# A change to a kernel

A Trainium2 kernel in Tile. Each change is traced through the code before it is run; then its result is given, and at the end why.

## The inputs

From the reference program:

~~~python
D_MODEL = 1024
BATCH = 1
SEQ = 256
DEPTH = 2
N_MIXERS = 4
GROUP_WIDTH = D_MODEL // N_MIXERS
HEADS = 4
HEAD_DIM = GROUP_WIDTH // HEADS
CONV_WIDTH = 3
SGU_CHUNK = 128
GLA_KEY_DIM = HEAD_DIM // 2
GLA_GATE_RANK = 16
GLA_GATE_NORMALIZER = 16.0
LA_CHUNK = 16
D_FF = 2816
N_EXPERTS = 8
TOP_K = 2
D_FF_EXPERT = 3584
N_MOD = 6
N_DENSE_LAYERS = (DEPTH + 1) // 2
N_MOE_LAYERS = DEPTH // 2
EPS = 1e-6
PROJ_SIZES = (
    GROUP_WIDTH, GROUP_WIDTH, GROUP_WIDTH,
    GROUP_WIDTH, GROUP_WIDTH,
    HEADS * GLA_KEY_DIM, HEADS * GLA_KEY_DIM, GROUP_WIDTH,
    GLA_GATE_RANK, GROUP_WIDTH,
    GROUP_WIDTH, GROUP_WIDTH, GROUP_WIDTH, GROUP_WIDTH,
)
IN_PROJ_WIDTH = sum(PROJ_SIZES)
N_HEADS = 16
HEAD_DIM_2 = D_MODEL // N_HEADS
HD = N_HEADS * HEAD_DIM_2
ROT_DIM = HEAD_DIM_2 // 4
ROPE_THETA = 500000.0
Q_BLOCK = 128
N_KV_GROUPS = 2
HEADS_PER_GROUP = N_HEADS // N_KV_GROUPS
CMP_LEN = 32
CMP_STRIDE = 16
CMP_HIDDEN = 256
SLC_LEN = 64
SLC_TOPK = 16
WIN = 512
def setup_inputs(seed=0):
    out = dict(first_inputs(seed))
    for name, value in second_inputs(seed + 1).items():
        if name != "x":
            out[name + "_2"] = value
    return out
def setup_inputs(seed=0):
    import zlib
    import numpy as np
    out = dict(_drawn_inputs(seed))
    spreads = {}
    factors = {'norm_ffn_g': 3.015,
     'sgu_norm_g': 8.0,
     'sgu_b': 8.0,
     'gla_b_gate': 5.515,
     'gla_norm_g': 7.513,
     'hgrn_lower_bounds': 3.35,
     'hgrn_norm_g': 8.0,
     'a_norm_2': 4.768,
     'a_b_f_2': 2.891,
     'a_q_gain_2': 8.0,
     'a_k_gain_2': 7.142,
     'kv_norm_2': 8.0,
     'kc_pe_2': 22.148,
     'vc_pe_2': 63.003,
     'kc_gain_2': 8.0,
     'ks_gain_2': 8.0,
     'kw_gain_2': 8.0,
     'b_norm_2': 8.0,
     'b_b_gate_2': 46.884,
     'b_q_gain_2': 8.0,
     'f_norm_2': 2.698,
     'f_conv_b_2': 5.654}
    for name, (base, spread) in spreads.items():
        noise = np.random.default_rng([zlib.crc32(name.encode()), seed]).standard_normal(out[name].shape)
        drawn = base * np.exp(spread * noise) if base else spread * noise
        out[name] = jnp.asarray(drawn.astype(out[name].dtype))
    for name, factor in factors.items():
        out[name] = (out[name] * factor).astype(out[name].dtype)
    return out
~~~

## The kernel

This version passes the check below. Parts that the changes do not touch are left out, as marked.

~~~python
from contextlib import ExitStack, contextmanager
import numpy as np
import concourse.bass as bass
import concourse.tile as tile
from concourse import mybir
from concourse._compat import with_exitstack
FT = mybir.dt.float32
FR = mybir.dt.float32r
BF = mybir.dt.bfloat16
I32 = mybir.dt.int32
U32 = mybir.dt.uint32
AF = mybir.ActivationFunctionType
OP = mybir.AluOpType
AX = mybir.AxisListType
P = 128
T = 256
D = 1024
NE = 8
# ... lines 19 to 26 left out
def _ts1024(w):
    return w.reshape(-1, 2, P, D).transpose(0, 2, 1, 3).reshape(-1, P, 2048)
def _kcol(w):
    return w.reshape(-1, P, w.shape[1]).transpose(1, 0, 2)
class Cols:
    def __init__(self):
        self.at, self.parts, self.n, self.early = {}, [], 0, 0
# ... lines 34 to 38 left out
        self.at[name] = (self.n, a.shape[1])
        self.n += a.shape[1]
        self.parts.append(a)
    def array(self):
        return np.ascontiguousarray(np.concatenate(self.parts, 1).astype(np.float32, copy=False))
# ... lines 44 to 110 left out
SHAPES = {n: np.zeros(s, np.float32) for n, s in dict(
    c=(1, D), norm_mix_g=(2, D), norm_ffn_g=(2, D), b_ada=(2, 6 * D), conv_w=(2, 3, 256), gla_b_gate=(2, P),
    gla_norm_g=(2, 64), hgrn_norm_g=(2, 64), hgrn_lower_bounds=(2, 256), gla_w_gate=(2, 16, P), f_conv_b_2=(2, 5632), f_conv_w_2=(2, 3, 5632),
    final_norm_g=(D,), a_norm_2=(1, D), a_q_gain_2=(1, 64), a_k_gain_2=(1, 64), kc_gain_2=(64,), ks_gain_2=(64,), kw_gain_2=(64,), b_q_gain_2=(1, 64),
# ... lines 115 to 118 left out
def pack(a):
    a = {k: np.asarray(v) for k, v in a.items()}
    o = {"x": a["x"].reshape(T, D), "w_ada": a["w_ada"]}
# ... lines 122 to 136 left out
    o["kvg"] = a["kv_norm_2"].reshape(1, D)
# ... lines 138 to 140 left out
    for n in ("1", "3"):
        w = a["moe_w" + n][0].reshape(NE, 2, 4, P, 7, 512).transpose(0, 4, 1, 3, 2, 5)
        o["moe" + n] = w.reshape(NE, 14, P, 2048)
    o["moe2"] = a["moe_w2"][0].reshape(NE, 14, 2, P, D).transpose(0, 1, 3, 2, 4).reshape(NE, 14, P, 2048)
# ... lines 145 to 148 left out
    w = a["kv_w_2"].reshape(D, 6, P)
    o["kv_w"] = np.concatenate([_ws(w[:, 0:2].reshape(D, 256)), _ws(w[:, [2, 4]].reshape(D, 256)),
                                _ts256(w[:, [3, 5]].reshape(D, 256))])
# ... lines 152 to 155 left out
    o["b_in"] = _ws(w[:, :D].reshape(D, 2, 8, 64).transpose(0, 2, 1, 3).reshape(D, D))
    o["b_g"] = _kcol(w[:, D:])
    o["b_out"] = _ts1024(a["b_w_out_2"][0].reshape(2, 8, 64, D).transpose(1, 0, 2, 3).reshape(D, D))
# ... lines 159 to 163 left out
class Stream:
# ... lines 165 to 170 left out
        self.held = 0
        self.across, self.AHEAD, self.pinned = False, -1, 0
        self.lent, self.other, self.until = [], [], 0
# ... lines 174 to 192 left out
    def split_to(self, n, pool=False):
        n = min(n, self.SPLIT - self.pinned) - sum(self.across <= self.units[h // 2][1] for h in range(self.used, self.cut))
        while n > 0 and self.cut < 2 * len(self.units):
            u, h = divmod(self.cut, 2)
            if self.units[u][1]:
# ... lines 198 to 203 left out
                self.nc.scalar.copy(hi, src)
# ... lines 205 to 222 left out
        before, self.AHEAD = self.AHEAD, -1
# ... lines 224 to 243 left out
class Core:
# ... lines 245 to 255 left out
        self.psum = pool("psum", bufs=8, space=bass.MemoryType.PSUM)
# ... lines 257 to 264 left out
    def row(self, ap):
        self.names += 1
        t = self.mine.tile([P, D], FT, name=f"row{self.names}", tag="row", bufs=3)
# ... lines 268 to 271 left out
        ps = self.ps("warm")
# ... lines 273 to 275 left out
    def spread(self, row, cols):
        for c in range(2):
# ... lines 278 to 281 left out
            self.nc.scalar.copy(row[:, c * 512:(c + 1) * 512], ps)
    def ps(self, name="ps"):
        self.names += 1
        return self.psum.tile([P, 512], FT, name=f"{name}{self.names}", tag="ps")
    def w(self, shape, name, dtype=FT, bufs=1):
        self.names += 1
        n = 4 * int(np.prod(shape[1:]))
        tag = next(t for t in self.classes if t >= n)
        if self.own and tag == 4096:
            return self.own.pool.tile(shape, dtype, name=f"{name}_{self.names}", tag="own", bufs=5)
        return self.work.tile(shape, dtype, name=f"{name}_{self.names}", tag=f"c{tag}", bufs=self.classes[tag])
# ... lines 293 to 327 left out
    def split_into(self, hi, lo, src, hi_eng="v"):
        if hi_eng == "v":
            self.nc.vector.tensor_copy(hi, src)
        else:
            self.nc.scalar.copy(hi, src)
# ... lines 333 to 347 left out
    def rows(self):
        self.names += 1
        return (self.nrm.tile([P, 4], FT, name=f"st{self.names}", tag="st", bufs=4),
                self.nrm.tile([P, D], FT, name=f"xn{self.names}", tag="xn", bufs=2))
    def turn_rows(self, xn, c):
        ps = self.ps("tr").rearrange("p (k t) -> p k t", k=4)
# ... lines 354 to 356 left out
    def feat(self, tt, c, ps, gain, shift):
# ... lines 358 to 371 left out
        if not late:
            nc.scalar.copy(hi, tmp)
# ... lines 374 to 392 left out
    def summed(self, tt, row, n):
# ... lines 394 to 396 left out
        if n == 0:
            self.nc.vector.tensor_scalar(st[:, 2:3], st[:, 0:1], 1.0 / D, EPS, op0=OP.mult, op1=OP.add)
    def scaled(self, tt, row, then):
        st, xn = row
        self.rms(st[:, 3:4], st[:, 1:2], 1.0 / D, st[:, 2:3])
# ... lines 402 to 411 left out
        ps = [[self.turn_rows(xn, c) for c in range(2)] for _, xn in rows]
# ... lines 413 to 477 left out
        ps = self.ps("fu")
# ... lines 479 to 490 left out
        ps = [self.ps("tu"), self.ps("tu")]
# ... lines 492 to 507 left out
        ps = self.ps("nr")[:n, :T]
# ... lines 509 to 518 left out
    def setup(self):
        nc, a, keep = self.nc, self.a, self.keep
        self.kc, self.kv = constants(), vectors(SHAPES)
        self.x = keep.tile([P, 2, D], FT, name="x")
# ... lines 523 to 557 left out
    def ada(self, l, g):
        nc = self.nc
        ps = self.ps("ada")
# ... lines 561 to 572 left out
        nc.scalar.copy(row, ps)
# ... lines 574 to 585 left out
        if g > 0:
            v = 2 if g == 1 else 5
            j0 = 0 if g == 1 else 2
            gate = self.row(self.a["rows_b"][l:l + 1, v * D:(v + 1) * D])
# ... lines 590 to 625 left out
    def linear(self, q, scale, masks, k, la, v, gain, gated, out):
# ... lines 627 to 654 left out
        ps = self.ps("lt")
# ... lines 656 to 659 left out
        nc.scalar.copy(kut.rearrange("p a f -> p (a f)"), ps[:, :2 * nt * P])
        ps = [self.ps("lsc") for _ in range(hg)]
# ... lines 662 to 683 left out
        ps = [self.ps("lkv") for _ in range(4)]
# ... lines 685 to 695 left out
        for i in range(nt):
            for r in range(4):
# ... lines 698 to 701 left out
                else:
                    nc.scalar.copy(o, s)
            self.names += 1
            d = self.mine.tile([P, 64, 16], FT, name=f"ldec{self.names}", tag="row", bufs=3)
            nc.scalar.copy(d, dec[:, None, i * 16:(i + 1) * 16].to_broadcast([P, 64, 16]))
# ... lines 707 to 733 left out
    def mixers(self, l, fill):
# ... lines 735 to 741 left out
        def tok(ps, tag):
            t = self.w([P, 2, 256], tag)
            for tt in range(2):
                nc.scalar.copy(t[:, tt], ps[tt][:, :256])
            return t
        def whole(ps, tag):
            t = self.w([P, 2, T], tag)
            nc.scalar.copy(t, ps)
# ... lines 750 to 764 left out
        ps = unit()
# ... lines 766 to 777 left out
        ps = self.ps("la")
# ... lines 779 to 791 left out
        ps = self.tok_unit()
# ... lines 793 to 806 left out
        ps = self.ps("sgm").rearrange("p (a t) -> p a t", a=2)
# ... lines 808 to 820 left out
        ps = unit()
        v.tensor_tensor(z, ps, z, op=OP.mult)
# ... lines 823 to 830 left out
        ps = unit()
        v.tensor_tensor(cv, ps, cv, op=OP.mult)
# ... lines 833 to 918 left out
    def routing(self, l, n):
# ... lines 920 to 922 left out
        for cols, name in ((gain, "gr"), (shift, "sr")):
            rows.append(self.w([P, D], name))
            self.spread(rows[-1], cols)
        bias, weight = self.w([P, 8], "rb"), self.w([P, 8, 8], "rw")
        ps = self.ps("rb")[:, :8]
        for k in range(8):
            nc.tensor.matmul(ps, shift[:, k:k + 1].to_broadcast([P, P]), self.router[:, k], start=k == 0, stop=k == 7)
        nc.scalar.copy(bias, ps)
        nc.gpsimd.tensor_tensor(weight, self.router, gain[:, :, None].to_broadcast([P, 8, 8]), op=OP.mult)
        return rows, weight, bias
    def close_routed(self, acc, items, gate, mod, _):
# ... lines 934 to 937 left out
        hs = [[t.rearrange("p a b -> p (a b)")[:, tt * D:(tt + 1) * D] for tt in range(2)] for t in self.hT]
# ... lines 939 to 944 left out
        def turn(tt, n):
            ps = self.turn_rows(self.x[:, tt], n)
            t = self.nrm.tile([P, 4, P], FT, name=f"xt{tt}{n}", tag="tf", bufs=2)
            nc.scalar.copy(t, ps)
# ... lines 949 to 956 left out
        def split(tt, n):
            s = slice(n * 512, (n + 1) * 512)
            self.split_into(hs[0][tt][:, s], hs[1][tt][:, s], rows[tt][1][:, s], "s")
        def scaled(tt):
            st, xn = rows[tt]
            self.rms(st[:, 3:4], st[:, 1:2], 1.0 / D, st[:, 2:3])
# ... lines 963 to 966 left out
        for tt in range(2):
            st, xn = rows[tt]
            for n in range(2):
# ... lines 970 to 981 left out
                if n == 0:
                    v.tensor_scalar(st[:, 2:3], st[:, 0:1], 1.0 / D, EPS, op0=OP.mult, op1=OP.add)
# ... lines 984 to 1006 left out
        ps = self.ps("rank")
# ... lines 1008 to 1015 left out
        return hs, pl
# ... lines 1017 to 1031 left out
        ps = self.ps("all")
# ... lines 1033 to 1046 left out
    def turn_places(self, pl, i=0):
        pt = self.aside([P, T], "pt", FR, "tf")
        ps = self.ps("plt")
        for tt in range(2):
            self.nc.tensor.transpose(ps[:, tt * P:(tt + 1) * P], pl[:, tt, i].bitcast(FT), self.cc("ident"))
        self.nc.scalar.copy(pt, ps[:, :T])
        return pt
    def gather(self, pl, h):
        nc = self.nc
        n = pl.shape[2]
        out = [(self.w([P, 8, P], "xh", FR), self.w([P, 8, P], "xl", FR)) for _ in range(n)]
        for c in range(0, 8, 4 // n):
            ps = self.ps("ga").rearrange("p (k e t) -> p k e t", e=n, t=P)
            for k in range(4 // n):
                f = slice((c + k) * P, (c + k + 1) * P)
                for i in range(4):
                    tt, part = divmod(i, 2)
                    nc.tensor.matmul(ps[:, k], h[part][tt][:, f], pl[:, tt], start=i == 0, stop=i == 3)
            for e, (hi, lo) in enumerate(out):
                s = slice(c, c + 4 // n)
                self.split_into(hi[:, s], lo[:, s], ps[:, :, e], "s")
            yield out
    def chunk_mm(self, xg, half):
        ps = self.ps("h")
        for q in range(4):
            wh, wl = (t.rearrange("p (k c) -> p k c", k=2) for t in half())
            for k in range(2):
                j = 2 * q + k
                self.mm3(ps, (xg[0][:, j], xg[1][:, j]), (wh[:, k], wl[:, k]), j == 0, j == 7)
        return ps
    def chunk_gate(self, a, b):
        s = self.aside([P, 512], "es", FT, "xn")
        self.nc.scalar.activation(s, a, AF.Silu)
        self.nc.vector.tensor_tensor(s, b, s, op=OP.mult)
        return s
    def chunk_turn(self, s):
        ps = self.ps("et")
        for k in range(4):
            self.nc.tensor.transpose(ps[:, k * P:(k + 1) * P], s[:, k * P:(k + 1) * P], self.cc("ident"))
        hi, lo = self.w([P, 4, P], "egh", FR), self.w([P, 4, P], "egl", FR)
        f = lambda t: t.rearrange("p k t -> p (k t)")
        self.split_into(f(hi), f(lo), ps, "s")
        return hi, lo
    def chunk_down(self, y, g, half, first, last):
        for k in range(4):
            wh, wl = half()
            for n in range(2):
                self.chunk_step(y, g, (wh, wl), n, k, first, last)
    def chunk_step(self, y, g, w, n, k, first, last):
        s = slice(n * 512, (n + 1) * 512)
        self.mm3(y[n], (g[0][:, k], g[1][:, k]), (w[0][:, s], w[1][:, s]), first and k == 0, last and k == 3)
    def scatter(self, y, pt, comb):
        nc, v = self.nc, self.nc.vector
        hi, lo = self.w([P, D], "yh", FR), self.w([P, D], "yl", FR)
        def split(*halves):
            parts = [slice(n * 512, (n + 1) * 512) for n in halves]
            for n, s in zip(halves, parts):
                v.tensor_tensor(y[n], y[n], self.gate[1, 2][:, s], op=OP.mult)
            for n, s in zip(halves, parts):
                nc.scalar.copy(hi[:, s], y[n])
            for n, s in zip(halves, parts):
                v.tensor_tensor(lo[:, s], y[n], hi[:, s].bitcast(FT), op=OP.subtract)
        def move(tt, n):
            s = slice(n * 512, (n + 1) * 512)
            ps = self.ps("sc")
            for i, t in enumerate((hi, lo)):
                nc.tensor.matmul(ps, pt[:, tt * P:(tt + 1) * P], t[:, s], start=i == 0, stop=i == 1)
            x = self.x[:, tt, s]
            v.scalar_tensor_tensor(x, ps, comb[tt], x, op0=OP.mult, op1=OP.add)
        return split, move
    def experts(self, hs, pl, late, done):
        nc = self.nc
        comb = lambda e: [self.comb[:, tt, e:e + 1] for tt in range(2)]
        half = self.s.half
        self.s.ahead(2)
        *_, xgs = self.gather(pl, hs)
        pt = None
        prev = y = nxt = None
        moves = []
        def finish():
            nonlocal y, moves
            e, c, g, p = prev
            if c == 0:
                y = [self.ps("y"), self.ps("y")]
# ... lines 1131 to 1135 stand in the diff
        for e in range(NE):
            xg = xgs[e % 2]
            for c in range(7):
                a = self.chunk_mm(xg, half)
                for move, *m in moves:
                    move(*m)
                moves = []
                if pt is None:
                    pt = self.turn_places(pl)
                    self.weights()
                if prev:
                    prev = (prev[0], prev[1], self.chunk_turn(prev[2]), prev[3])
                b = self.chunk_mm(xg, half)
                s = self.chunk_gate(a, b)
                if prev:
                    finish()
                if e < NE - 1 and e % 2:
                    if c == 2:
                        npl = self.places(self.ranks(e + 1) + self.ranks(e + 2))
                    if c == 3:
                        nxt = self.gather(npl, hs)
                    if c > 2:
                        ready = next(nxt)
# ... lines 1159 to 1166 stand in the diff
                pt = npt
                if e % 2:
                    xgs, pl = ready, npl
        g = self.chunk_turn(prev[2])
        self.exp_ln()
        w = self.s.halves(4)
        split, move = self.scatter(y, pt, comb(NE - 1))
        for k in range(4):
            self.chunk_step(y, g, w[k], 0, k, False, True)
        split(0)
        for k in range(4):
            self.chunk_step(y, g, w[k], 1, k, False, True)
            if k == 2:
                move(0, 0)
                self.s.ahead(1, True)
        split(1)
        first, second = done
        first(0, 0, nc.vector)
        move(0, 1)
        first(0, 1, nc.gpsimd)
        for n in range(2):
            move(1, n)
        second()
    def over(self, hs):
        assert not self.s.other
        n = self.nc.values_load(self.most[0:1, 0:1], min_val=0, max_val=T)
        self.more.close()
        self.own = self.stack("over")
        with self.tc.If(n > P):
            with self.tc.For_i(0, NE, 1) as expert:
                self.overflow(expert, hs)
        self.own.close()
        self.own = None
    def overflow(self, e, hs):
        nc = self.nc
        rc = self.w([P, 2, 2], "rc")
        for i, t in enumerate((self.rank, self.comb)):
            for tt in range(2):
                nc.vector.tensor_copy(rc[:, i, tt:tt + 1], t[:, tt, bass.ds(e, 1)])
        col = lambda i: [rc[:, i, tt:tt + 1] for tt in range(2)]
        def halves(name, c):
            for i in range(4):
                raw = self.w([P, D], "oraw")
                nc.sync.dma_start(raw, self.a[name][bass.ds(e, 1), 2 * c + i // 2, :, i % 2 * D:(i % 2 + 1) * D]
                                  .rearrange("o p f -> (o p) f"))
                yield self.split_of(raw, [P, D], "os", "s")
        pl = self.places(col(0), float(P))
        *_, (xg,) = self.gather(pl, hs)
        pt = self.turn_places(pl)
        y = [self.ps("y"), self.ps("y")]
        for c in range(7):
            a = self.chunk_mm(xg, halves("moe1", c).__next__)
            b = self.chunk_mm(xg, halves("moe3", c).__next__)
            self.chunk_down(y, self.chunk_turn(self.chunk_gate(a, b)), halves("moe2", c).__next__, c == 0, c == 6)
        split, move = self.scatter(y, pt, col(1))
        split(0, 1)
        for tt in range(2):
            for n in range(2):
                move(tt, n)
    def exp_ln(self):
        self.nc.scalar.preload_act_table_set("natural_log_exp_and_others")
    def inv_rms(self, y, ms):
        self.inv_newton(y, ms, self.inv_guess(y, ms))
    def inv_guess(self, y, ms):
        nc = self.nc
        t = self.w(list(y.shape), "ir")
        nc.scalar.activation(y, ms, AF.Ln, bias=self.eps)
        nc.scalar.activation(y, y, AF.Exp, scale=-0.5)
        nc.scalar.activation(t, y, AF.Square)
        return t
    def inv_newton(self, y, ms, t):
        v = self.nc.vector
        v.scalar_tensor_tensor(t, ms, EPS, t, op0=OP.add, op1=OP.mult)
        v.scalar_tensor_tensor(y, t, 3.0, y, op0=OP.subtract, op1=OP.mult)
    def mean_norm(self, ps, gain, n=2 * T):
        g = self.mean_norm_in_two(ps, gain, n)
        next(g)
        return next(g)
    def mean_norm_in_two(self, ps, gain, n=2 * T):
        g = self.mean_norm_steps(ps, gain, n)
# ... lines 1247 to 1250 left out
    def mean_norm_steps(self, ps, gain, n=2 * T):
# ... lines 1252 to 1254 left out
        nc.scalar.copy(o, ps[:, :n])
# ... lines 1256 to 1267 left out
    def combined(self, fg, ag):
# ... lines 1269 to 1286 left out
        def norm(tt):
# ... lines 1288 to 1291 left out
            v.tensor_scalar(e[:, 0:1], st[:, 2:3], 1.0 / D, EPS * EPS, op0=OP.mult, op1=OP.add)
            v.scalar_tensor_tensor(e[:, 1:2], st[:, 0:1], EPS / D, e[:, 0:1], op0=OP.mult, op1=OP.add)
            self.rms(e[:, 2:3], st[:, 3:4], 1.0 / D, e[:, 1:2])
# ... lines 1295 to 1318 left out
        def last(tt):
            st = rows[tt][0]
            self.rms(st[:, 1:2], st[:, 0:1], 1.0 / D, self.eps)
            v.scalar_tensor_tensor(self.x[:, tt], self.x[:, tt], st[:, 1:2], fg, op0=OP.mult, op1=OP.mult)
        return (first, second), last
    def forgetting(self, last, next_norm):
# ... lines 1325 to 1328 left out
        vt = self.w([P, 2, D], "vt")
        def v_unit(u):
# ... lines 1331 to 1333 left out
            for tt in range(2):
                nc.scalar.copy(vt[:, tt, u * 256:(u + 1) * 256], ps[tt][:, :256])
# ... lines 1336 to 1409 left out
        def turn(t):
            pt = []
            for hh in range(2):
# ... lines 1413 to 1416 left out
                nc.scalar.copy(o, ps[:, :3 * P]) if hh else v.tensor_copy(o, ps[:, :3 * P])
# ... lines 1418 to 1488 left out
        ps = self.ps("rp")
# ... lines 1490 to 1496 left out
    def compress(self, raw):
# ... lines 1498 to 1519 left out
        ps = self.ps("cmp")
# ... lines 1521 to 1530 left out
        nc.scalar.copy(x, ps[:64, :256])
# ... lines 1532 to 1539 left out
        ps = self.ps("cmt")
# ... lines 1541 to 1544 left out
        ps = self.ps("kc")
# ... lines 1546 to 1553 left out
        ps = self.ps("vc")
# ... lines 1555 to 1569 left out
    def sparse(self, rows, brow, hT, next_norm):
# ... lines 1571 to 1576 left out
        for tt in range(2):
            nc.scalar.copy(vt[:, tt].rearrange("p b g d -> p (b g d)"), self.first[tt][:, :256])
        ps = self.feat_unit()
        raw = self.w([P, 2, T], "raw")
        nc.scalar.copy(raw.rearrange("p a t -> p (a t)"), ps)
# ... lines 1582 to 1658 left out
        def compressed_turn(u):
# ... lines 1660 to 1664 left out
            nc.scalar.copy(o, ps[:, :T])
# ... lines 1666 to 1688 left out
        def turn(t, tt):
# ... lines 1690 to 1693 left out
            for h in range(1 + tt):
# ... lines 1695 to 1698 left out
                v.tensor_copy(o[:, c], ps) if h else nc.scalar.copy(o[:, c], ps)
# ... lines 1700 to 1798 left out
    def plan(self):
# ... lines 1800 to 1817 left out
        for l in range(2):
# ... lines 1819 to 1827 left out
            else:
                for st in range(NE * 7 + 1):
                    if st < NE * 7:
                        e, c = divmod(st, 7)
                        units += [(a[n][e, 2 * c + i], True) for n in ("moe1", "moe3") for i in range(2)]
                    if st:
                        e, c = divmod(st - 1, 7)
                        units += [(a["moe2"][e, 2 * c + i], True) for i in range(2)]
                        if st == 7 * (NE - 1):
# ... lines 1837 to 1878 left out
        many = (n for part in self.FILL for n in part)
# ... lines 1880 to 1937 left out
def body(ctx, tc, a, out, stop=None):
    ctx.enter_context(tc.manual_schedule())
    Core(ctx, tc, a, out, stop).run()
def kernel(**inputs):
# ... lines 1942 to 1947 left out
    out = nc.dram_tensor("out_0_dram", (T, D), FT, kind="ExternalOutput").ap()
# ... lines 1949 to 1951 left out
    return r.results[0]["out_0_dram"].reshape(1, T, D)
~~~

## The check

Each version is built for the chip and then run in the instruction-level simulator with its race detector on. The run must end, and the outputs must be finite and agree with the reference within bounds. A version can fail by a data race, a semaphore race, a deadlock, NaN or inf, wrong values, a read of memory that it has not written, or a refusal by the build. The simulator fills memory that was never written with NaN and refuses most reads of bytes that still belong to an earlier tile. Tile gives a tile its slot at its first write; tiles of one tag take their slots in the order in which the code first writes them, while other ready work may be reordered; a deadlock over slots is found when the kernel is built.

## Change 1, to the kernel above

~~~diff
--- before.py
+++ after.py
@@ -1131,6 +1131,8 @@
             self.chunk_down(y, g, half, c == 0, c == 6)
             if c == 6:
                 split, move = self.scatter(y, p, comb(e))
+                if e == NE - 2:
+                    self.over(hs)
                 split(0, 1)
                 moves = [(move, tt, n) for tt in range(2) for n in range(2)]
         for e in range(NE):
@@ -1159,8 +1161,6 @@
                 if e < NE - 1 and c == 4:
                     npt = self.turn_places(npl if e % 2 else pl, 1 - e % 2)
                 prev = (e, c, s, pt)
-                if e == NE - 1 and c == 0:
-                    self.over(hs)
                 if e == NE - 1 and c == 4:
                     late()
             if e < NE - 1:
~~~

### Trace

1. Hunk one, inside `finish`: after `split, move = self.scatter(y, p, comb(e))` and before `split(0, 1)`, `self.over(hs)` now runs when the finished expert is `NE - 2`. It spans the two PSUM tiles `y` (tag "ps", 8 slots), the SBUF tiles `hi`, `lo` (made by `self.w`), and the pools `more` and `own`. Hunk two removes the call that stood after `prev = (e, c, s, pt)` at `e == NE - 1 and c == 0`.

2. How often and when does the new call run? The tests in `finish` use `e, c, g, p = prev`.
   - First trip (e=0, c=0): `prev` is None, so `finish` is skipped.
   - Middle trip (e=3, c=2): `prev` is (3, 1), so c is not 6.
   - Trip e=3, c=0: `prev` is (2, 6), so c == 6 holds but 2 is not 6.
   - Trip e=7, c=0: `prev` is (6, 6), so the call runs.
   - Trip e=7, c=6: `prev` is (7, 5), so no call.

   It runs once, in the same trip as the removed call and only `split(0, 1)` plus list building earlier. The later `if` tests between the places need e < NE - 1, and e is 7.

3. Does the weight stream stand elsewhere at `assert not self.s.other`? The last stream use before both places is `self.chunk_down(y, g, half, c == 0, c == 6)`, which is above the call. `split` calls no `half()`, so the stream state at the assertion is unchanged.

4. Can `hi` and `lo` come from the pool that `over` closes or creates? They are made in `scatter` while `self.own` is still None, so `w` takes `self.work.tile(...)`, tag c4096. `self.own = self.stack("over")` is set only afterwards. Their first write is now `nc.scalar.copy(hi[:, s], y[n])` after the loop, so they take no slot during `over`; before the change they held two through it. In `overflow` the 4096-byte tiles (`xh`, `xl`, `oraw`, the pair from `split_of`, `yh`, `yl`) go to tag "own". No c4096 demand arises there that could wait on them.

5. Is PSUM short, now that expert 6's `y` must survive the loop? Two of eight slots stay held, since `split(0, 1)` reads them later. Six remain for `overflow`. At c=0: `a` 1, `b` 1, then `chunk_gate` reads both, "et" 1, then inner `y` 2. For c=1 to 6: `y` 2, `a`, `b`, "et", at most 5. `gather` uses one tile per step and splits it before yielding; the "plt" tile is copied out at once. At the end: `y` 2 and "sc" tiles that each `move` drains. The outer `a`, `b` of e=7, c=0 were consumed by `s = self.chunk_gate(a, b)` before `finish`. The body of `places` is left out; its results precede the inner `y`. Five fits in six. A strict ring would be a concern, yet the main loop already holds `y` over seven chunks of `a`, `b`, "et", far more than eight tiles, so slots come from those that are free.

6. Could the inner matmuls damage the held `y`? The Trainium skill's PSUM page says a first matmul clears accumulate bits over its whole bank, leaving data. The outer `y` group ended with `last and k == 3` at c == 6, so no accumulation is pending, and separate tiles occupy separate banks. `overflow` binds its own local `y`, `split`, `move`, so the nonlocal `y` in `finish` is not rebound.

7. Do later readers lose anything when `self.more.close()` runs earlier? The lines making `more` are left out. `split` newly follows the close and reads `y` (psum), `self.gate[1, 2]` and its own `hi`, `lo`. The gate row comes from `self.mine` through `row`, and expert 7's final `split` also reads it after the close. `p`, `s`, `pt` and `comb` were live over the earlier call too, because `moves` run at c=1 and `prev` holds `s` and `pt`.

8. Values: `y[n]` times gate, then `hi`, `lo`, gives the same numbers wherever the loop stands. The additions to `self.x` keep their order: overflow first, then expert 6's `moves`. If no expert exceeds 128 tokens, `If(n > P)` skips the body and `y` is merely read later.

9. The riskiest new access is the read of expert 6's `y` banks after the loop. `y = [self.ps("y"), self.ps("y")]` gives each a slot not released until `split` has read it, and the loop needs only five of the other six. Nothing traced leads to a fault; the forecast is that the version passes, with the unseen builder handling of a PSUM tile across the conditional loop as the remaining doubt.

Verdict before the run: it passes the check (chance of passing: 85 in 100).

### Result

The version deadlocked.

~~~text
DeadlockException: Deadlock detected!
Tile ga772_12941 (needed by I-12918, BassTileConditionalBlock from kernel.py::1195) is waiting for a slot of tag 'ps' of pool 'psum' (bufs=8); only 2 of that tag's slots are held (by y726_11991, y727_11992), but this control-flow block can't start until as many are free as its body uses.
If the tiles on a line above must be live at the same time, raise bufs= for their tag or give some of them another tag.
  line 1949, in kernel: with tile.TileContext(nc) as tc:
~~~

## Why change 1 failed

Another version passed the same check. Against the failing version:

~~~diff
--- before.py
+++ after.py
@@ -1130,9 +1130,13 @@
                 y = [self.ps("y"), self.ps("y")]
             self.chunk_down(y, g, half, c == 0, c == 6)
             if c == 6:
+                if e == NE - 2:
+                    t = self.w([P, D], "yt")
+                    nc.scalar.copy(t[:, :512], y[0])
+                    nc.vector.tensor_copy(t[:, 512:], y[1])
+                    y = [t[:, :512], t[:, 512:]]
+                    self.over(hs)
                 split, move = self.scatter(y, p, comb(e))
-                if e == NE - 2:
-                    self.over(hs)
                 split(0, 1)
                 moves = [(move, tt, n) for tt in range(2) for n in range(2)]
         for e in range(NE):
~~~

The rule comes from the message: "this control-flow block can't start until as many are free as its body uses". The block is the `tc.If(n > P)` in `over`, and ga772 is the "ga" tile of `gather` in its body.

The change puts `self.over(hs)` between `scatter` and `split(0, 1)`. `scatter` itself touches no PSUM; the inner `split` is the last reader of `y`. So y726 and y727, likely expert 6's pair, stay held across the call. The printed body asks for 2 "ga", 1 "plt", 2 "y", 21 for seven chunks of `a`, `b`, "et", and 4 "sc": 30 tiles of tag 'ps', `places` not counted. Six free slots were refused, so the builder's figure is above six, likely all eight. The two held slots free only after `split(0, 1)`, which is written after the block, and `tc.manual_schedule()` in `body` keeps each engine's written order: a cycle.

In the passing kernel `split(0, 1)` ran first, and `chunk_gate` had consumed `a` and `b`, so nothing printed kept a 'ps' slot.

The repair's two copies into `t` and `y = [t[:, :512], t[:, 512:]]` empty both banks before `over`; `split` then works on SBUF. That cures the cycle. Moving `scatter` below the call is not what frees the banks.

On a chip. The build stops while the instructions are being ordered, so no program exists and nothing reaches a chip.

The trace in hindsight. Step 5 went wrong. It saw that two of eight slots stay held, then concluded "Five fits in six", a peak of tiles live at once inside `overflow`. It assumed that the builder admits the block on that peak and lets slots recycle inside it, as the unrolled main loop does. The message shows otherwise for the admission: the block can't start until as many slots are free as its body uses.

The printed `with self.tc.If(n > P):` around a `For_i` marked the place: such a block is scheduled as one discrete unit, so its demand should have been set against free slots at entry. Summing its `self.ps` calls gives 30, more than the tag's eight slots. The same body passes in the kernel above, so its demand at entry is at most eight, and only 6 were free. Placing `split(0, 1)` after the call, under `tc.manual_schedule()`, which keeps each engine's written order, shows that the two cannot drain first.

Even as a live peak, five is loose: `chunk_gate` consumes `a` and `b` before "et" is written, so the printed chunk lines need about four. Step 9 repeated the faulty closure and left the block's treatment as a mere doubt. Steps 2, 4, 6 and 8 stand against the printed code; neither run tests them separately.

To carry over. When a change moves a Tile `If` or loop block ahead of the last reader of a PSUM tile, compare the slots free at entry with what the whole body uses of that tag, up to the tag's `bufs`, not with the body's live peak.
